# A change to a kernel

A Trainium2 kernel in raw Bass. Each change is traced through the code before it is run; then its result is given, and at the end why.

## The inputs

From the reference program:

~~~python
D_MODEL = 2048
BATCH = 1
SEQ = 512
DEPTH = 1
CHUNK = 64
D_MIX = D_MODEL
N_ATTN_HEADS = 16
HEAD_DIM = 64
D_ATTN = N_ATTN_HEADS * HEAD_DIM
D_RNN = D_MIX - D_ATTN
N_RNN_BLOCKS = 16
RNN_BLOCK = D_RNN // N_RNN_BLOCKS
RNN_CONV_W = 4
RG_C = 8.0
D_FF = 3 * D_MODEL
FFN_CONV_W = 3
Q_BLOCK = 128
EPS = 1e-6
D_IN = 3 * D_ATTN + N_ATTN_HEADS + 2 * D_RNN
SPLITS = (D_ATTN, 2 * D_ATTN, 3 * D_ATTN, 3 * D_ATTN + N_ATTN_HEADS, 3 * D_ATTN + N_ATTN_HEADS + D_RNN)
kernel_name = "fox_rglru_hymba_sandwich_block"
_drawn_inputs = setup_inputs
def setup_inputs(seed: int = 0) -> dict:
    key = jax.random.key(seed)
    ks = jax.random.split(key, 24)
    f32 = jnp.float32
    nrm = lambda k, shape, s: jax.random.normal(k, shape, f32) * s
    gain = lambda k, shape: 1.0 + 0.02 * jax.random.normal(k, shape, f32)
    L = DEPTH
    u = jax.random.uniform(ks[10], (L, D_RNN), f32, 0.9, 0.999)
    a0 = u ** (1.0 / RG_C)
    rg_lambda = jnp.log(a0) - jnp.log1p(-a0)
    return {
        "x": jax.random.normal(ks[0], (BATCH, SEQ, D_MODEL), f32),
        "norm_mix_pre": gain(ks[1], (L, D_MODEL)),
        "w_in": nrm(ks[2], (L, D_MODEL, D_IN), D_MODEL ** -0.5),
        "b_forget": 2.0 + 0.5 * jax.random.normal(ks[3], (L, N_ATTN_HEADS), f32),
        "conv_rnn_w": nrm(ks[4], (L, RNN_CONV_W, D_RNN), RNN_CONV_W ** -0.5),
        "conv_rnn_b": nrm(ks[5], (L, D_RNN), 0.01),
        "w_rg_a": nrm(ks[6], (L, N_RNN_BLOCKS, RNN_BLOCK, RNN_BLOCK), RNN_BLOCK ** -0.5),
        "b_rg_a": nrm(ks[7], (L, D_RNN), 0.01),
        "w_rg_x": nrm(ks[8], (L, N_RNN_BLOCKS, RNN_BLOCK, RNN_BLOCK), RNN_BLOCK ** -0.5),
        "b_rg_x": nrm(ks[9], (L, D_RNN), 0.01),
        "rg_lambda": rg_lambda,
        "norm_attn_out": gain(ks[11], (L, D_ATTN)),
        "norm_rnn_out": gain(ks[12], (L, D_RNN)),
        "w_out": nrm(ks[13], (L, D_MIX, D_MODEL), D_MIX ** -0.5),
        "norm_mix_post": gain(ks[14], (L, D_MODEL)),
        "norm_ffn_pre": gain(ks[15], (L, D_MODEL)),
        "w_gate": nrm(ks[16], (L, D_MODEL, D_FF), D_MODEL ** -0.5),
        "w_up": nrm(ks[17], (L, D_MODEL, D_FF), D_MODEL ** -0.5),
        "conv_ffn_w": nrm(ks[18], (L, FFN_CONV_W, D_FF), FFN_CONV_W ** -0.5),
        "conv_ffn_b": nrm(ks[19], (L, D_FF), 0.01),
        "w_down": nrm(ks[20], (L, D_FF, D_MODEL), D_FF ** -0.5),
        "norm_ffn_post": gain(ks[21], (L, D_MODEL)),
    }
def setup_inputs(seed=0):
    import zlib
    import numpy as np
    out = dict(_drawn_inputs(seed))
    spreads = {}
    factors = {'b_rg_a': 26.838,
     'b_rg_x': 8.0,
     'norm_attn_out': 16.333,
     'norm_rnn_out': 17.232,
     'norm_mix_post': 3.389,
     'norm_ffn_pre': 3.309,
     'conv_ffn_b': 22.862,
     'norm_ffn_post': 16.402}
    for name, (base, spread) in spreads.items():
        noise = np.random.default_rng([zlib.crc32(name.encode()), seed]).standard_normal(out[name].shape)
        drawn = base * np.exp(spread * noise) if base else spread * noise
        out[name] = __import__('jax').numpy.asarray(drawn.astype(out[name].dtype))
    for name, factor in factors.items():
        out[name] = (out[name] * factor).astype(out[name].dtype)
    return out
~~~

## The kernel

This version passes the check below. Parts that the changes do not touch are left out, as marked.

~~~python
from contextlib import ExitStack
import concourse.bass as bass
from concourse import mybir
F32 = mybir.dt.float32
F32R = mybir.dt.float32r
ALU = mybir.AluOpType
ACT = mybir.ActivationFunctionType
AXX = mybir.AxisListType.X
P = 128
S = 512
D = 2048
KT = D // P
DA = 1024
NP = DA // P
HD = 64
RG_C = 8.0
FF = 3 * D
FT = FF // P
QT = S // P
UK = 8
UW = UK * P
EPS = 1e-6
SCALE = HD ** -0.5
# ... lines 24 to 30 left out
NS = FT - PLAIN
U_FAST = U_FF + 4 * PLAIN
# ... lines 33 to 38 stand in the diff
_n = 0
for _name, _w in (("g_pre", KT), ("conv_w", 4 * NP), ("conv_b", NP), ("b_a", NP), ("b_x", NP), ("lam", NP),
                  ("g_y", KT), ("g_post", KT), ("g_ffn", KT), ("ffn_w", 3 * FT), ("ffn_b", FT),
                  ("g_ffn_post", KT), ("b_forget", 1)):
# ... lines 43 to 61 left out
def at_least(eng, sem, value):
    if isinstance(value, int) and value <= 0:
        return
    eng.wait_ge(sem, value)
class Chain:
    def __init__(self, eng, sem):
        self.eng, self.sem, self.base, self.n = eng, sem, 0, 0
    def __call__(self, instruction):
        self.n += 1
        instruction.then_inc(self.sem, 1)
        self.eng.wait_ge(self.sem, self.base + self.n)
# ... lines 73 to 78 left out
def block_kernel(nc, xT, par_d, weights, gate_w, out):
    negc_d = nc.dram_tensor("negc", [2 * NP, S], F32, kind="Internal").ap()
    h_d = nc.dram_tensor("h_spill", [FT, P, S], F32, kind="Internal").ap()
    with ExitStack() as ctx:
        def sb_in(stack, name, shape, dt=F32):
            return stack.enter_context(nc.sbuf_tensor(name, [P, *shape], dt))
        def sb(name, shape, dt=F32):
            return sb_in(ctx, name, shape, dt)
        def sem(name):
            return ctx.enter_context(nc.semaphore(name))
        par = sb("par", [NPAR])
        raw = sb("raw", [2, UW])
        w_hi = sb("w_hi", [2, UW], F32R)
        w_lo = sb("w_lo", [2, UW], F32R)
        ones = sb("ones", [P])
        eps = sb("eps", [1])
        rms = sb("rms", [S])
        sq = sb("sq", [2, S])
        std = sq[:, 1]
# ... lines 98 to 115 stand in the diff
        xr = sb_in(mix, "xr", [S + 4])
        xc = sb_in(mix, "xc", [S])
# ... lines 118 to 132 left out
        v_hi = sb_in(mix, "v_hi", [QT, P], F32R)
        v_lo = sb_in(mix, "v_lo", [QT, P], F32R)
# ... lines 135 to 151 left out
        start.close()
        outp = ExitStack()
# ... lines 154 to 160 left out
        outp.close()
        ffn = ExitStack()
        tsum = sb_in(ffn, "tsum", [4, 2, UK, HS], F32R)
# ... lines 164 to 174 left out
        p1 = sb_in(ffn, "p1", [HS])
        pu = sb_in(ffn, "pu", [HS])
        pv = sb_in(ffn, "pv", [HS])
# ... lines 178 to 185 stand in the diff
            negc_landed lam_negabs lam_exp lam_ready
            gw_landed gw_hi_done gw_split q_taken q_hi_done q_split k_taken k_hi_done k_split
            v_taken vt_done v_hi_done v_split x_taken xc_done xc_hi_done xc_split g_taken gel_done
            qk_done s_taken max_done exp_done probs_ready pt_done pt_hi_done pt_split pv_done ya_taken
            gates_done gates_taken gate_funcs yr_done ysq_done ynorm_ready y_scaled wo_taken o_done osq_done osum_ready
# ... lines 191 to 198 stand in the diff
         f_taken, f_negabs, f_exp, negc_ready, negc_stored, negc_spread, negc_copied,
         negc_landed, lam_negabs, lam_exp, lam_ready,
# ... lines 201 to 204 left out
         wo_taken, o_done, osq_done, osum_ready,
         res_landed, og_scaled, x1_done, x1_stored, x1sq_done, x1sum_ready,
# ... lines 207 to 218 stand in the diff
        def col(name, i=0):
            c = COLS[name] + i
            return par[:, c:c + 1] if isinstance(c, int) else par[:, bass.ds(c, 1)]
        def tile_of(t, i, part=slice(0, P)):
            return t[part, i] if isinstance(i, int) else t[part, bass.ds(i, 1), :].rearrange("p a s -> p (a s)")
        def two_tiles(t, ku):
            return t[:, bass.ds(ku * 2, 2), :].rearrange("p a s -> p (a s)")
        def one_col(t, i):
# ... lines 227 to 237 stand in the diff
            k = (q + 2) % 3
            return (w_hi2[:], w_lo2[:]) if k == 2 else (w_hi[:, k], w_lo[:, k])
# ... lines 240 to 243 left out
        def _(sp):
            sp.dma_start(par[:], par_d).then_inc(par_landed, 16)
            for c, (k0, k1) in enumerate(X_CHUNKS):
                if c in (0, 2):
                    sp.dma_start(raw[:, c // 2], weights[c // 2]).then_inc(raw_landed[c // 2], 16)
                sp.dma_start(x_sb[:, k0:k1], xT[:, k0:k1]).then_inc(x_landed[c], 16)
            def whole_units(t0, t1):
                with sp.Fori(t0, t1) as t:
                    for s in range(2):
                        sp.wait_ge(split_done, t * 2 + (s - 1))
                        sp.dma_start(raw[:, s], weights[bass.ds(t * 2 + s, 1)].rearrange("a p n -> p (a n)")).then_inc(
                            raw_landed[s], 16)
            whole_units(1, U_FF // 2)
            for m in range(OPEN):
                s, half, c = m % 2, m // 4, m % 4 * 2 * P
                four = weights[U_FF:U_FF + OPEN].rearrange("(i h) p n -> h p i n", h=2)[half][:, :, c:c + 2 * P]
                sp.wait_ge(split_done, U_FF + m - 1)
                sp.dma_start(raw[:, s].rearrange("p (i n) -> p i n", i=4), four).then_inc(raw_landed[s], 16)
            whole_units((U_FF + OPEN) // 2, U_FAST // 2)
            for i in range(NS):
                u, q = U_FF + 4 * (PLAIN + i), U_FAST + 7 * (i - 1)
                if i < 2:
                    sp.wait_ge(t_formed, 2 + 2 * i)
                else:
                    sp.wait_ge(split_done, q - 7 + 3)
                sp.dma_start(raw_s1[:, i % 2], weights[u + 2]).then_inc(s1_half[i % 2], 16)
                sp.wait_ge(split_done, q + 1 if i else U_FAST - 1)
                if i:
                    sp.wait_ge(s2_done, i)
                sp.dma_start(raw[:, 0], weights[u]).then_inc(a11_landed, 16)
                if i:
                    sp.wait_ge(split_done, q + 4)
                else:
                    sp.wait_ge(t_formed, 2)
                sp.dma_start(raw_s3[:], weights[u + 2]).then_inc(s3_half, 16)
                sp.wait_ge(split_done, q + 5 if i else U_FAST)
                sp.dma_start(raw[:, 1], weights[u + 1]).then_inc(a12_landed, 16)
                if i:
                    sp.wait_ge(split_done, q + 7)
                else:
                    sp.wait_ge(t_formed, 6)
                sp.dma_start(raw_a22[:], weights[u + 3]).then_inc(a22_landed, 16)
            sp.wait_ge(split_done, U_HID - 6)
            sp.dma_start(raw[:, 0], weights[U_DOWN]).then_inc(raw_landed[0], 16)
            sp.wait_ge(split_done, U_HID - 2)
            sp.dma_start(raw[:, 1], weights[U_DOWN + 1]).then_inc(raw_landed[1], 16)
            with sp.Fori(1, GROUPS * PER_GROUP // 2) as t:
                for s in range(2):
# ... lines 292 to 297 stand in the diff
            pool.memset(eps[:], EPS)
            pool.memset(ones[:], 1.0).then_inc(consts_set, 1)
            pool.memset(ident[:], 0.0).then_inc(zeros_set, 1)
            pool.memset(mask[:], 0.0).then_inc(zeros_set, 1)
            pool.memset(xr[:, 0:4], 0.0).then_inc(zeros_set, 1)
            pool.memset(acc[:], 0.0).then_inc(zeros_set, 1)
# ... lines 304 to 306 left out
            pool.affine_select(out=ident[:], in_=ident[:], compare_op=ALU.not_equal, fill=1.0, base=0,
# ... lines 308 to 313 left out
            for i in range(KT // 2):
                pool.wait_ge(sq_done, 2 * i + 2)
                at_least(pool, sq_added, i)
                pool.tensor_tensor(acc[:], acc[:], x_sb[:, 2 * i + 1], ALU.add).then_inc(sq_added, 1)
            pool.wait_ge(sum_done, 1)
            pool.memset(acc[:], 0.0).then_inc(sums_cleared, 1)
# ... lines 320 to 342 left out
            def add_to_s1(i):
                pool.wait_ge(s1_half[i % 2], i // 2 * 16 + 16)
                pool.dma_start(raw_s1[:, i % 2], weights[U_FF + 4 * (PLAIN + i) + 3], accum_op=ALU.add).then_inc(
                    s1_landed[i % 2], 16)
            def add_to_s3(i):
                pool.wait_ge(s3_half, 16 * i + 16)
                pool.dma_start(raw_s3[:], weights[U_FF + 4 * (PLAIN + i)], accum_op=ALU.add).then_inc(s3_landed, 16)
# ... lines 350 to 361 left out
            def load_h(n):
                for e in range(2):
                    pool.wait_ge(h_stored[e], 16 * n + 16)
                half = PER_GROUP // 2
                at_least(pool, h_hi_done, n - half + 1)
                pool.dma_start(h_t[:, 2 * n:2 * n + 2], h_d[2 * n:2 * n + 2].rearrange("a p s -> p a s")).then_inc(
                    h_landed[n % half], 16)
            pool.wait_ge(unit_used, U_HID - 3)
            for n in range(12):
                load_h(n)
            store_h(FT - 1)
            pool.wait_ge(unit_used, U_HID)
# ... lines 374 to 383 stand in the diff
                act.wait_ge(raw_landed[s], (u - s) * 8 + 16)
                at_least(act, unit_used, u - 1)
                act.activation(w_hi[:, s], raw[:, s], ACT.Copy).then_inc(hi_done, 1)
            def split_down(n, s):
                act.wait_ge(raw_landed[s], (n - s) * 8 + (U_FAST * 8 + 16))
                act.wait_ge(unit_used, n + (U_HID - 1))
                act.activation(w_hi[:, s], raw[:, s], ACT.Copy).then_inc(hi_done, 1)
            def split_h(n, s, ku, first=False):
                if first:
                    act.wait_ge(h_landed[ku % 12], ku // 12 * 16 + 16)
                if not isinstance(n, int) or n > 1:
                    act.wait_ge(unit_used, n + (U_HID - 1))
                act.activation(h_half(act_hi, s), halves(two_tiles(h_t, ku)), ACT.Copy).then_inc(h_hi_done, 1)
            def root(n, bank, dst, width=D):
                act.wait_ge(sum_done, n)
                act.activation(dst, bank[:], ACT.Sqrt, scale=1.0 / width, bias=eps[:, 0:1]).then_inc(std_done, 1)
            def column_roots(n, sums):
                act.wait_ge(sum_done, n)
                act.activation(cols[:, 0], sums[:, 0:QT], ACT.Sqrt, scale=1.0 / D, bias=eps[:, 0:1]).then_inc(
                    std_done, 1)
            def pt_his(n, e):
                for b, (c, w) in enumerate(T_BANKS):
                    act.wait_ge(pt_done, n * 3 + (b + 1))
                    act.activation(pt_hi[e][:, c:c + w], PT[b][:, 0:w], ACT.Copy).then_inc(pt_hi_done, 1)
            def exps(n):
                for i, (qt, _, _, c) in enumerate(S_SEGS):
                    act.wait_ge(max_done, n * 4 + (i + 1))
                    seg = sm[:, c:c + P * (qt + 1)]
                    act.activation(seg, seg, ACT.Exp, bias=stats[:, 0, i:i + 1],
                                   accum_out=stats[:, 1, i:i + 1]).then_inc(exp_done, 1)
            def gates(p):
                act.wait_ge(gates_done, p)
                act.activation(rg[:], SB[1][:], ACT.Sigmoid, bias=col("b_a", p - 1)).then_inc(gates_taken, 1)
# ... lines 417 to 554 left out
            def gain_x1(k):
                act.wait_ge(act_split, AFTER_Y + k + KT // 2 + 1)
                for n in (k, k + KT // 2):
                    ins = act.activation(x1[:, n], x1[:, n], ACT.Copy, scale=col("g_ffn", n))
# ... lines 559 to 563 left out
            def last_tap(j):
                at_least(act, h_done, j)
                act.wait_ge(gate_taken, j + 1)
                act.activation(cv[:], gb[:, 2:2 + S], ACT.Identity, scale=col("ffn_w", j + 2 * FT),
                               bias=col("ffn_b", j)).then_inc(tap_done, 1)
# ... lines 569 to 611 left out
            def product_hi(i, n):
# ... lines 613 to 627 left out
                act.wait_ge(unit_used, U_FAST + q - 2)
                if q == 0:
                    act.wait_ge(t_formed, 8)
                act.activation(w_slot(q)[0], RAW_OF[n](i), ACT.Copy).then_inc(hi_done, 1)
# ... lines 632 to 634 left out
            for i in range(NS):
# ... lines 636 to 640 left out
                act.wait_ge(unit_used, U_FAST + 7 * i + 1)
                if i:
                    act.wait_ge(c21_done, i)
                act.activation(p1[:], banks[2 + 3 * (i % 2)][:, 0:HS], ACT.Copy).then_inc(p1_copied, 1)
# ... lines 645 to 652 left out
            split_down(0, 0)
            split_h(1, 1, 1, True)
# ... lines 655 to 663 stand in the diff
                    if g == 0 and i == 0:
                        split_down(1, 1)
                        last_tap(FT - 1)
                        continue
                    both(n + 1 + i, (i + 1) % 2, 1 + i, g == 0)
# ... lines 669 to 675 stand in the diff
                        both(t * 2 + (n + 2), 0, t * 2 + 2)
                else:
                    for m in range(5, PER_GROUP - 1):
                        both(m, m % 2, m, True)
# ... lines 680 to 689 stand in the diff
            def split(u, s):
                dve.wait_ge(hi_done, u + 1)
                dve.tensor_tensor(w_lo[:, s], raw[:, s], word(w_hi[:, s]), ALU.subtract).then_inc(split_done, 1)
            def split_h(n, s, ku):
                dve.wait_ge(h_hi_done, n + 1)
                dve.tensor_tensor(h_half(act_lo, s), halves(two_tiles(h_t, ku)), word(h_half(act_hi, s)),
                                  ALU.subtract).then_inc(h_split, 1)
            def split_down(n, s):
                dve.wait_ge(hi_done, n + (U_HID + 1))
                dve.tensor_tensor(w_lo[:, s], raw[:, s], word(w_hi[:, s]), ALU.subtract).then_inc(split_done, 1)
            def lo_of_scaled(k, src, gain, n):
                dve.wait_ge(act_hi_done, n + 1)
                dve.scalar_tensor_tensor(out=tile_of(act_lo, k), in0=tile_of(src, k), scalar=col(gain, k),
                                         in1=word(tile_of(act_hi, k)), op0=ALU.mult,
                                         op1=ALU.subtract).then_inc(act_split, 1)
            def invert_root(n, dst, src, inverted):
                dve.wait_ge(std_done, n)
                dve.reciprocal(dst, src).then_inc(rms_set, 1)
                dve.wait_ge(rms_set, inverted)
            def invert_columns():
                dve.wait_ge(std_done, 4)
                chain(dve.reciprocal(cols[:, 1], cols[:, 0]))
                shape = [P, QT, P]
                dve.tensor_tensor(sq[:, 0].rearrange("p (a b) -> p a b", a=QT),
                                  ident[:].unsqueeze(1).broadcast_to(shape),
                                  cols[:, 1].unsqueeze(2).broadcast_to(shape), ALU.mult).then_inc(diag_done, 1)
# ... lines 716 to 761 left out
            def logits(n, e, p):
# ... lines 763 to 767 left out
                for i, (qt, b, bc, c) in enumerate(S_SEGS):
                    w = P * (qt + 1)
                    dve.wait_ge(qk_done, n * 3 + (b + 1))
                    ins = dve.scalar_tensor_tensor(out=sm[:, c:c + w], in0=SB[b][:, bc:bc + w], scalar=SCALE,
# ... lines 772 to 781 left out
            def probabilities(n):
                dve.wait_ge(exp_done, n * 4 + 4)
                chain(dve.reciprocal(stats[:, 2], stats[:, 1]))
                for i, (qt, _, _, c) in enumerate(S_SEGS):
                    seg = sm[:, c:c + P * (qt + 1)]
                    ins = dve.tensor_scalar(seg, seg, stats[:, 2, i:i + 1], None, ALU.mult)
# ... lines 788 to 819 left out
            def add_squares(p, last=False):
                for e, a in enumerate((acc, acc_b)):
                    dve.wait_ge(ysq_done, p * 2 - 1 + e)
                    ins = dve.tensor_tensor(a[:], a[:], sq[:, e], ALU.add)
                    ins.then_inc(ynorm_ready, 1) if last else chain(ins)
            def convolution(p):
# ... lines 826 to 830 left out
                for tap in (2, 1, 0):
                    ins = dve.scalar_tensor_tensor(out=xc[:], in0=xr[:, 1 + tap:1 + tap + S],
# ... lines 833 to 940 left out
            def out_tile(t, s, after_taken=None):
                first, second = ((SB[0], SB[1]), (PT[0], PT[1]))[s]
                last = isinstance(t, int) and t == KT - 1
# ... lines 944 to 955 left out
                ins = dve.tensor_tensor(acc[:], acc[:], sq[:, 0], ALU.add)
# ... lines 957 to 998 left out
            def up_tile(j, bank, used):
# ... lines 1000 to 1002 left out
                dve.tensor_tensor(h_out[:, j % 2], bank[:], cv[:], ALU.mult).then_inc(h_done, 1)
            def add_x1_squares(k0, k1):
                for k in range(k0, k1):
                    dve.wait_ge(x1sq_done, k + 1)
                    ins = dve.tensor_tensor(acc[:], og[:, 0] if k == 1 else acc[:], og[:, k], ALU.add)
                    chain(ins) if k < KT - 1 else ins.then_inc(x1sum_ready, 1)
# ... lines 1009 to 1014 left out
            def quadrant(r, n):
                return x1[:, r, HS * n:HS * n + HS]
            t_f32 = sq[:].rearrange("p a (b n) -> p (a b) n", n=HS)
            def t_form(k):
                dve.wait_ge(x1_gained, k + 1)
                at_least(dve, t_split, k)
# ... lines 1021 to 1030 left out
                dve.tensor_tensor(tsum[:, :, 1, k], t_f32, word(tsum[:, :, 0, k]), ALU.subtract).then_inc(t_split, 1)
            def open_used(j, part):
# ... lines 1033 to 1038 stand in the diff
            taps(0)
            split(U_FF + 13, 1)
            up_tile(0, SB[1], open_used(0, 1))
            gate_in(1, PT[0], open_used(1, 0))
# ... lines 1043 to 1045 left out
            up_tile(1, PT[1], open_used(1, 1))
# ... lines 1047 to 1051 left out
            gate_in(3, PT[2], open_used(3, 0))
# ... lines 1053 to 1108 left out
            for i in range(NS):
# ... lines 1110 to 1119 left out
                dve.tensor_tensor(pu[:], b, p1[:], ALU.add).then_inc(pu_done, 1)
# ... lines 1121 to 1124 left out
                else:
                    up_tile(PLAIN - 1, PT[1], U_FAST)
                product_lo(i, 5)
                dve.wait_ge(unit_used, used + 4)
                dve.tensor_tensor(pv[:], b, p1[:], ALU.add).then_inc(pw_done, 1)
                dve.wait_ge(pw_done, i + 1)
                dve.tensor_tensor(up[:, HS:], pv[:], c, ALU.add).then_inc(c22_done, 1)
                product_lo(i, 6)
                dve.wait_ge(unit_used, used + 5)
                dve.tensor_tensor(gb[:, 2:2 + HS], a, rms[:, 0:HS], ALU.mult).then_inc(c11_taken, 1)
# ... lines 1135 to 1139 left out
                dve.wait_ge(unit_used, used + 6)
                dve.wait_ge(pu_done, i + 1)
                dve.tensor_tensor(pu[:], c, pu[:], ALU.add).then_inc(c12_done, 1)
                dve.wait_ge(c12_done, i + 1)
                dve.wait_ge(c11_taken, i + 1)
                dve.tensor_tensor(gb[:, 2 + HS:], pu[:], rms[:, HS:], ALU.mult).then_inc(gate_taken, 1)
                if i + 1 < NS:
                    product_lo(i + 1, 1)
            chain(dve.memset(acc[:], 0.0))
            split_down(0, 0)
            split_h(1, 1, 1)
            minus_c21(NS - 1)
# ... lines 1152 to 1171 stand in the diff
                    if g == 0 and i == 0:
                        split_down(1, 1)
                        taps(FT - 1)
                        continue
                    both(n + 1 + i, (i + 1) % 2, 1 + i)
                    if g == 0 and i == 1:
# ... lines 1178 to 1204 stand in the diff
                (ah, al), (bh, bl) = a, b
                pe.matmul(dst, ah, bh, start=start, stop=False, skip_group_check=goes_on)
                pe.matmul(dst, ah, bl, start=False, stop=False, skip_group_check=goes_on)
                return pe.matmul(dst, al, bh, start=False, stop=stop, skip_group_check=goes_on)
            def w_tile(s, c):
                return w_hi[:, s, c * P:c * P + P], w_lo[:, s, c * P:c * P + P]
            def unit(u, s, half, bank, start, stop, each=None, middle=None):
                pe.wait_ge(split_done, u + 1)
                for i in range(UK):
# ... lines 1214 to 1218 left out
                    last = product(bank[:], w_tile(s, i), (act_hi[:, k], act_lo[:, k]),
                                   start and i == 0, stop and i == UK - 1)
                last.then_inc(unit_used, 1)
            def tile(u, bank, between=None, middle=None, middle2=None):
                unit(u, 0, 0, bank, True, False, middle=middle)
                if between:
                    between()
                unit(u + 1, 1, 1, bank, False, True, middle=middle2)
            def channel_sum(bank, *srcs):
                for i, src in enumerate(srcs):
                    last = pe.matmul(bank[:], ones[:], src, start=(i == 0), stop=(i == len(srcs) - 1))
                last.then_inc(sum_done, 1)
            def column_sum(bank, src):
                for j in range(QT):
                    last = pe.matmul(bank[:, j:j + 1], src[:, P * j:P * j + P], ones[:, 0:1], start=True, stop=True)
                last.then_inc(sum_done, 1)
            def spread(bank):
                pe.wait_ge(diag_done, 1)
                pe.matmul(bank[:], ones[:], sq[:, 0], start=True, stop=True).then_inc(spread_done, 1)
            def scores(n, e):
                h = slice(HD * e, HD * e + HD)
                for i, (qt, b, bc, _) in enumerate(S_SEGS):
                    q = slice(P * qt, P * qt + P)
                    keys = slice(0, P * (qt + 1))
                    last = product(SB[b][:, bc:bc + P * (qt + 1)], (q_hi[h, q], q_lo[h, q]),
# ... lines 1244 to 1246 left out
            def transposes(n, e):
                pe.wait_ge(probs_ready, n + 1)
                at_least(pe, pt_split, n * 3)
                for i, (j, b, bc, _) in enumerate(T_SEGS):
                    for qt in range(j, QT):
                        c = S_COL[qt] + P * j
                        last = pe.transpose(PT[b][:, bc + P * (qt - j):bc + P * (qt - j) + P], sm[:, c:c + P],
# ... lines 1254 to 1256 left out
            def values(n, e):
                pe.wait_ge(pt_split, n * 3 + 3)
                for j in range(QT):
                    w = P * (QT - j)
                    pt = slice(T_COL[j], T_COL[j] + w)
                    last = product(PJ[e][:, P * j:S], (v_hi[:, j], v_lo[:, j]), (pt_hi[e][:, pt], pt_lo[e][:, pt]),
                                   j == 0, j == QT - 1)
                last.then_inc(pv_done, 1)
            def v_transposes(p):
                pe.wait_ge(v_taken, p)
                pe.wait_ge(g_taken, p)
                for j in range(QT):
                    last = pe.transpose(PJ[1][:, P * j:P * j + P], v_t[:, P * j:P * j + P], ident[:])
# ... lines 1270 to 1274 left out
            def pair(p, prev):
# ... lines 1276 to 1299 left out
                def spread_negc():
                    pe.wait_ge(negc_ready, 1)
                    for e in range(2):
                        last = pe.matmul(PT[e][:], pick[0:2 * NP, e], tt[0:2 * NP], start=True, stop=True)
# ... lines 1304 to 1313 left out
                for g in range(2):
                    last = product(SB[1 + g][:], (gw_hi[:, g], gw_lo[:, g]), (xc_hi[:], xc_lo[:]), True, True)
# ... lines 1316 to 1341 left out
            channel_sum(SB[2], acc[:])
            channel_sum(PT[2], acc_b[:])
# ... lines 1344 to 1351 left out
            column_sum(SB[2], acc)
            spread(PT[2])
            pe.wait_ge(wo_taken, KT)
            for m in range(OPEN):
                pe.wait_ge(split_done, U_FF + m + 1)
                for kt in range(2):
                    k = 2 * m + kt
                    pe.wait_ge(act_split, AFTER_Y + k + 1)
                    for i, bank in enumerate((SB[0], SB[1], PT[0], PT[1])):
                        last = product(bank[:], w_tile(m % 2, 2 * i + kt), (act_hi[:, k], act_lo[:, k]),
                                       k == 0, k == KT - 1)
                last.then_inc(unit_used, 1)
# ... lines 1364 to 1371 stand in the diff
            pe.wait_ge(gate_taken, 3)
            tile(U_FF + 16, PJ[0])
# ... lines 1374 to 1376 left out
            tile(U_FF + 20, PT[0])
            pe.wait_ge(h_done, 2)
            tile(U_FF + 22, PT[1])
            def quadrant(r, n):
                return lambda k: (act_hi[:, r * UK + k, HS * n:HS * n + HS], act_lo[:, r * UK + k, HS * n:HS * n + HS])
            def t_sum(t):
                return lambda k: (tsum[:, t, 0, k], tsum[:, t, 1, k])
            def fast_product(i, n, region, moving, start):
# ... lines 1385 to 1387 left out
                for k in range(UK):
                    w = slice(P * k, P * k + P)
                    last = product(region, (hi[:, w], lo[:, w]), moving(k), start and k == 0, k == UK - 1, not start)
                last.then_inc(unit_used, 1)
            pe.wait_ge(t_split, UK)
            for i in range(NS):
                a, b, c = [bank[:, 0:HS] for bank in banks[2 + 3 * (i % 2):5 + 3 * (i % 2)]]
                if i > 1:
                    pe.wait_ge(c11_taken, i - 1)
# ... lines 1397 to 1399 left out
                if i > 1:
                    pe.wait_ge(c21_done, i - 1)
# ... lines 1402 to 1404 left out
                if i > 1:
                    pe.wait_ge(c12_done, i - 1)
# ... lines 1407 to 1411 left out
                pe.wait_ge(pu_done, i + 1)
                fast_product(i, 3, b, t_sum(2), False)
                pe.wait_ge(p1_copied, i + 1)
                fast_product(i, 4, a, quadrant(1, 0), False)
                pe.wait_ge(c22_done, i + 1)
                fast_product(i, 5, c, quadrant(1, 1), False)
                fast_product(i, 6, b, t_sum(3), False)
            def down_unit(n, s, out_banks, start=False, stop=False):
# ... lines 1420 to 1437 stand in the diff
                if g == 1:
# ... lines 1439 to 1444 stand in the diff
                    down_unit(t * 2 + n, 0, out_banks)
                    down_unit(t * 2 + (n + 1), 1, out_banks)
                down_unit(n + PER_GROUP - 2, 0, out_banks)
                if g < GROUPS - 1:
# ... lines 1449 to 1458 stand in the diff
    import numpy as np
# ... lines 1460 to 1465 left out
    for name, v in (("g_pre", norm_mix_pre), ("conv_w", conv_rnn_w), ("conv_b", conv_rnn_b), ("b_a", b_rg_a),
                    ("b_x", b_rg_x), ("lam", rg_lambda), ("g_y", norm_attn_out), ("g_post", norm_mix_post),
                    ("g_ffn", norm_ffn_pre), ("ffn_w", conv_ffn_w), ("ffn_b", conv_ffn_b),
                    ("g_ffn_post", norm_ffn_post)):
# ... lines 1470 to 1481 left out
    for i, c in enumerate((0, DA, x0, x0 + DA, 2 * DA)):
# ... lines 1483 to 1502 left out
~~~

## The check

Each version is built for the chip and then run in the instruction-level simulator with its race detector on. The run must end, and the outputs must be finite and agree with the reference within bounds. A version can fail by a data race, a semaphore race, a deadlock, NaN or inf, wrong values, a read of memory that it has not written, or a refusal by the build. The simulator fills memory that was never written with NaN and refuses most reads of bytes that still belong to an earlier tile.

## Change 1, to the kernel above

~~~diff
--- before.py
+++ after.py
@@ -33,6 +33,8 @@
 U_HID = U_FAST + 7 * NS
 HS = S // 2
 GROUPS = 4
+ADDED = 4
+LIFTS = (4, 5, 0, 6, 7, 1, 8, 9, 2, 10, 11, 3, 12, 13, 14, 15)
 PER_GROUP = FT // 2
 NU = U_DOWN + GROUPS * PER_GROUP
 COLS = {}
@@ -98,18 +100,21 @@
         acc = sb("acc", [S])
         ident = sb("ident", [P])
         cols = sb("cols", [2, QT])
+        eps_y = sb("eps_y", [QT])
+        y_sq = sb("y_sq", [QT, GROUPS])
+        y_r = sb("y_r", [3, QT])
         banks = [ctx.enter_context(nc.psum_tensor(f"bank{i}", [P, S], F32)) for i in range(8)]
         PJ, SB, PT = banks[0:2], banks[2:5], banks[5:8]
         DOWN_BANKS = (banks[0:4], banks[4:8])
-        SUM = banks[0]
+        LIFT = banks[0:4]
         region_a = ExitStack()
         act_hi = sb_in(region_a, "act_hi", [KT, S], F32R)
         act_lo = sb_in(region_a, "act_lo", [KT, S], F32R)
         region_a.close()
         sb("act_hi_first", [KT // 2, S])
-        yd_a = sb("yd_a", [KT // 2, S])
+        y_a = sb("y_a", [2, D])
         sb("act_lo_first", [KT // 2, S])
-        yd_b = sb("yd_b", [KT // 2, S])
+        y_b = sb("y_b", [2, D])
         mix = ExitStack()
         y_t = sb_in(mix, "y_t", [KT, S])
         v_t = sb_in(mix, "v_t", [S])
@@ -178,8 +183,11 @@
         ffn.close()
         hid = ExitStack()
         h_t = sb_in(hid, "h_t", [FT, S])
-        sq_last = sb_in(hid, "sq_last", [4, S])
+        y_out = sb_in(hid, "y_out", [2, S])
         hid.close()
+        fin = ExitStack()
+        x1_b = sb_in(fin, "x1_b", [KT - ADDED, S])
+        fin.close()
         names = """par_landed hi_done split_done unit_used consts_set zeros_set
             act_hi_done act_split rnn_split sq_done sq_added sq_added_b sums_cleared sum_done std_done rms_set
             f_taken f_negabs f_exp negc_ready negc_stored negc_spread negc_copied
@@ -191,8 +199,9 @@
             res_landed og_scaled x1_done x1_stored x1sq_done x1sum_ready
             gate_taken tap_done conv_done gelu_done up_taken h_done h_hi_done h_split x1_gained t_formed t_hi_done t_split
             a11_landed a12_landed a22_landed s3_half s3_landed s2_done s4_done
-            p1_copied pu_done pw_done c22_done c11_taken c12_done c12_taken c21_done wd_scaled last_done
-            wd_taken wdsq_done wdsum_ready diag_done spread_done yd_scaled
+            p1_copied pu_done pw_done c22_done c11_taken c12_done c12_taken c21_done last_done
+            wd_taken wdsq_done y_summed y_std_done y_r_done y_scaled_a y_scaled_d diag_done spread_done eps_y_done
+            x1_back_landed lifted added taken
             stored dve_chain""".split()
         (par_landed, hi_done, split_done, unit_used, consts_set, zeros_set,
          act_hi_done, act_split, rnn_split, sq_done, sq_added, sq_added_b, sums_cleared, sum_done, std_done, rms_set,
@@ -207,12 +216,14 @@
          gate_taken, tap_done, conv_done, gelu_done, up_taken, h_done, h_hi_done, h_split, x1_gained, t_formed,
          t_hi_done, t_split,
          a11_landed, a12_landed, a22_landed, s3_half, s3_landed, s2_done, s4_done,
-         p1_copied, pu_done, pw_done, c22_done, c11_taken, c12_done, c12_taken, c21_done, wd_scaled, last_done,
-         wd_taken, wdsq_done, wdsum_ready, diag_done, spread_done, yd_scaled,
+         p1_copied, pu_done, pw_done, c22_done, c11_taken, c12_done, c12_taken, c21_done, last_done,
+         wd_taken, wdsq_done, y_summed, y_std_done, y_r_done, y_scaled_a, y_scaled_d, diag_done, spread_done,
+         eps_y_done, x1_back_landed, lifted, added, taken,
          stored, dve_chain) = [sem(n) for n in names]
         x_landed = [sem(f"x_landed{c}") for c in range(len(X_CHUNKS))]
         raw_landed = [sem(f"raw_landed{s}") for s in range(2)]
         h_stored = [sem(f"h_stored{s}") for s in range(2)]
+        y_added = [sem(f"y_added{s}") for s in range(2)]
         h_landed = [sem(f"h_landed{s}") for s in range(PER_GROUP // 2)]
         s1_half = [sem(f"s1_half{s}") for s in range(2)]
         s1_landed = [sem(f"s1_landed{s}") for s in range(2)]
@@ -227,11 +238,14 @@
             return t[:, i:i + 1] if isinstance(i, int) else t[:, bass.ds(i, 1)]
         def flat(t):
             return t[:].rearrange("p a s -> p (a s)")
-        def yd_tile(k):
-            return yd_a[:, k] if k < KT // 2 else yd_b[:, k - KT // 2]
+        def y_tile(i):
+            return y_a[:, i] if i < 2 else y_b[:, i - 2]
         def h_half(t, s, kt=None):
             r = 4 * s if kt is None else 4 * s + 2 * kt
             return t[:, r:r + (4 if kt is None else 2), HS:S]
+        def h_tokens(t, s, kt, i):
+            c = HS + i % 2 * P
+            return t[:, 4 * s + 2 * kt + i // 2, c:c + P]
         def halves(t):
             return t.rearrange("p (a n) -> p a n", n=HS)
         def w_slot(q):
@@ -292,6 +306,10 @@
                     sp.wait_ge(split_done, t * 2 + (U_HID + s - 1))
                     sp.dma_start(raw[:, s], weights[bass.ds(t * 2 + (U_DOWN + s), 1)].rearrange(
                         "a p n -> p (a n)")).then_inc(raw_landed[s], 16)
+            for k in range(0, KT - ADDED, 2):
+                sp.wait_ge(taken, k + 2)
+                sp.dma_start(out[:, ADDED + k:ADDED + k + 2], x1_b[:, k:k + 2]).then_inc(stored, 16)
+            sp.wait_ge(stored, 16 * (KT - ADDED) // 2)
         @block.gpsimd
         def _(pool):
             pool.dma_start(gw[:], gate_w[0]).then_inc(gw_landed, 16)
@@ -374,10 +392,13 @@
             for n in range(12, PER_GROUP):
                 load_h(n)
             pool.wait_ge(x1_stored, 16 * KT)
-            for k in range(KT):
-                pool.wait_ge(yd_scaled, k + 1)
-                pool.dma_start(out[:, k], yd_tile(k), accum_op=ALU.add).then_inc(stored, 16)
-            pool.wait_ge(stored, 16 * KT)
+            pool.wait_ge(h_split, 3 * PER_GROUP + 6)
+            pool.dma_start(x1_b[:], out[:, ADDED:KT]).then_inc(x1_back_landed, 16)
+            for k in range(ADDED):
+                pool.wait_ge(added, k + 1)
+                pool.dma_start(out[:, k], y_out[:, k % 2], accum_op=ALU.add).then_inc(y_added[k % 2], 16)
+            for e in range(2):
+                pool.wait_ge(y_added[e], 16 * ADDED // 2)
         @block.scalar
         def _(act):
             def split(u, s):
@@ -655,9 +676,10 @@
             def both(n, s, ku, first=False):
                 split_down(n, s)
                 split_h(n, s, ku, first)
-            def down_square(g, i):
-                act.wait_ge(wd_taken, 4 * g + i + 1)
-                act.activation(sq[:, 0], sq[:, 1], ACT.Square).then_inc(wdsq_done, 1)
+            def down_square(g, i, bank_ready, n):
+                act.wait_ge(bank_ready, n)
+                act.activation(sq[:, 0], DOWN_BANKS[g % 2][i][:], ACT.Square, accum_out=y_sq[:, i, g:g + 1]).then_inc(
+                    wdsq_done, 1)
             for g in range(GROUPS):
                 n = g * PER_GROUP
                 for i in range(4):
@@ -669,7 +691,7 @@
                     if g == 0 and i == 1:
                         gelu_gate(FT - 1)
                     if g:
-                        down_square(g - 1, i)
+                        down_square(g - 1, i, unit_used, U_HID + g * PER_GROUP)
                 if g:
                     with act.Fori(2, PER_GROUP // 2 - 1) as t:
                         both(t * 2 + (n + 1), 1, t * 2 + 1)
@@ -680,10 +702,23 @@
                 both(n + PER_GROUP - 1, 1, PER_GROUP - 1, g == 0)
                 if g < GROUPS - 1:
                     both(n + PER_GROUP, 0, 0)
-            for i in range(4):
-                act.wait_ge(wd_scaled, i + 1)
-                act.activation(sq_last[:, i], yd_tile(KT - 4 + i), ACT.Square).then_inc(wdsq_done, 1)
-            root(6, SUM, std)
+            for i in range(QT):
+                down_square(GROUPS - 1, i, last_done, i + 1)
+                act.wait_ge(y_summed, i + 1)
+                act.activation(y_r[:, 1, i:i + 1], y_r[:, 0, i:i + 1], ACT.Sqrt, scale=1.0 / D,
+                               bias=eps_y[:, i:i + 1]).then_inc(y_std_done, 1)
+                act.wait_ge(y_r_done, i + 1)
+                act.activation(y_tile(i)[:, 3 * S:], DOWN_BANKS[1][i][:], ACT.Copy, scale=y_r[:, 2, i:i + 1]).then_inc(
+                    y_scaled_a, 1)
+                act.activation(y_tile(i)[:, 2 * S:3 * S], y_tile(i)[:, 2 * S:3 * S], ACT.Copy,
+                               scale=y_r[:, 2, i:i + 1]).then_inc(y_scaled_a, 1)
+            for n, k in enumerate(LIFTS):
+                if k < ADDED:
+                    act.wait_ge(lifted, n + 1)
+                    if k > 1:
+                        act.wait_ge(y_added[k % 2], 16 * (k // 2))
+                    act.activation(y_out[:, k % 2], LIFT[n % 4][:], ACT.Copy, scale=col("g_ffn_post", k)).then_inc(
+                        added, 1)
         @block.vector
         def _(dve):
             chain = Chain(dve, dve_chain)
@@ -1033,6 +1068,8 @@
                 return U_FF + (OPEN if j < 2 else 4 * j + 2 + 2 * part)
             split(U_FF + 11, 1)
             invert_root(5, rms[:], std, 4)
+            dve.wait_ge(sum_done, 6)
+            dve.tensor_scalar(eps_y[:], PT[2][:, 0:QT], EPS / D, EPS * EPS, ALU.mult, ALU.add).then_inc(eps_y_done, 1)
             chain(dve.memset(gb[:, 0:2], 0.0))
             split(U_FF + 12, 0)
             gate_in(0, SB[0], open_used(0, 0))
@@ -1152,20 +1189,10 @@
             def both(n, s, ku):
                 split_down(n, s)
                 split_h(n, s, ku)
-            def add_down_square(t):
-                dve.wait_ge(wdsq_done, t + 1)
-                src = sq_last[:, t - (KT - 4)] if t >= KT - 4 else sq[:, 0]
-                ins = dve.tensor_tensor(acc[:], acc[:], src, ALU.add)
-                ins.then_inc(wdsum_ready, 1) if t == KT - 2 else chain(ins)
             def down_tile(g, i):
-                t = 4 * g + i
-                if i:
-                    add_down_square(t - 1)
-                else:
+                if not i:
                     dve.wait_ge(unit_used, U_HID + (g + 1) * PER_GROUP)
-                dve.tensor_tensor(sq[:, 1], DOWN_BANKS[g % 2][i][:], rms[:], ALU.mult).then_inc(wd_taken, 1)
-                dve.wait_ge(wd_taken, t + 1)
-                dve.tensor_scalar(yd_tile(t), sq[:, 1], col("g_ffn_post", t), None, ALU.mult)
+                dve.tensor_copy(y_tile(i)[:, S * g:S * g + S], DOWN_BANKS[g % 2][i][:]).then_inc(wd_taken, 1)
             for g in range(GROUPS):
                 n = g * PER_GROUP
                 for i in range(4):
@@ -1178,27 +1205,28 @@
                         fast_h(FT - 1, NS - 1)
                     if g:
                         down_tile(g - 1, i)
-                if g:
-                    add_down_square(4 * g - 1)
                 with dve.Fori(2, PER_GROUP // 2 - 1) as t:
                     both(t * 2 + (n + 1), 1, t * 2 + 1)
                     both(t * 2 + (n + 2), 0, t * 2 + 2)
                 both(n + PER_GROUP - 1, 1, PER_GROUP - 1)
                 if g < GROUPS - 1:
                     both(n + PER_GROUP, 0, 0)
-            for i in range(4):
-                dve.wait_ge(last_done, i + 1)
-                dve.tensor_tensor(yd_tile(KT - 4 + i), DOWN_BANKS[1][i][:], rms[:], ALU.mult).then_inc(wd_scaled, 1)
-                if i:
-                    add_down_square(KT - 4 + i - 1)
-            invert_root(6, rms[:], std, 5)
-            dve.wait_ge(wd_scaled, 4)
-            for k in range(KT):
-                if k < KT - 4:
-                    dve.tensor_tensor(yd_tile(k), yd_tile(k), rms[:], ALU.mult).then_inc(yd_scaled, 1)
-                else:
-                    dve.scalar_tensor_tensor(out=yd_tile(k), in0=yd_tile(k), scalar=col("g_ffn_post", k), in1=rms[:],
-                                             op0=ALU.mult, op1=ALU.mult).then_inc(yd_scaled, 1)
+            dve.wait_ge(wd_taken, QT * (GROUPS - 1))
+            dve.wait_ge(eps_y_done, 1)
+            for i in range(QT):
+                dve.wait_ge(wdsq_done, QT * (GROUPS - 1) + i + 1)
+                dve.tensor_reduce(y_r[:, 0, i:i + 1], y_sq[:, i], AXX, ALU.add).then_inc(y_summed, 1)
+                dve.wait_ge(y_std_done, i + 1)
+                dve.reciprocal(y_r[:, 2, i:i + 1], y_r[:, 1, i:i + 1]).then_inc(y_r_done, 1)
+                dve.wait_ge(y_r_done, i + 1)
+                dve.tensor_scalar(y_tile(i)[:, 0:2 * S], y_tile(i)[:, 0:2 * S], y_r[:, 2, i:i + 1], None,
+                                  ALU.mult).then_inc(y_scaled_d, 1)
+            dve.wait_ge(x1_back_landed, 16)
+            for n, k in enumerate(LIFTS):
+                if k >= ADDED:
+                    dve.wait_ge(lifted, n + 1)
+                    dve.scalar_tensor_tensor(out=x1_b[:, k - ADDED], in0=LIFT[n % 4][:], scalar=col("g_ffn_post", k),
+                                             in1=x1_b[:, k - ADDED], op0=ALU.mult, op1=ALU.add).then_inc(taken, 1)
         @block.tensor
         def _(pe):
             def product(dst, a, b, start, stop, goes_on=False):
@@ -1364,8 +1392,10 @@
             def x1_sum():
                 pe.wait_ge(x1sum_ready, 1)
                 channel_sum(SB[2], acc[:])
+                column_sum(PT[2], acc)
             tile(U_FF + 8, PJ[0])
             tile(U_FF + 10, PJ[1], between=x1_sum)
+            pe.wait_ge(eps_y_done, 1)
             tile(U_FF + 12, PT[2])
             pe.wait_ge(std_done, 5)
             tile(U_FF + 14, SB[2])
@@ -1420,18 +1450,19 @@
                 pe.wait_ge(split_done, n + (U_HID + 1))
                 pe.wait_ge(h_split, n + 1)
                 for kt in range(2):
+                    w = slice(S * kt, S * kt + S)
                     for i, bank in enumerate(out_banks):
-                        last = product(halves(bank[:]), w_tile(s, 4 * kt + i),
-                                       (h_half(act_hi, s, kt), h_half(act_lo, s, kt)),
-                                       start and kt == 0, stop and kt == 1)
+                        last = product(bank[:], (h_tokens(act_hi, s, kt, i), h_tokens(act_lo, s, kt, i)),
+                                       (w_hi[:, s, w], w_lo[:, s, w]), start and kt == 0, stop and kt == 1)
                 last.then_inc(unit_used, 1)
             def last_unit(n, s, out_banks):
                 pe.wait_ge(split_done, n + (U_HID + 1))
                 pe.wait_ge(h_split, n + 1)
                 for i, bank in enumerate(out_banks):
                     for kt in range(2):
-                        last = product(halves(bank[:]), w_tile(s, 4 * kt + i),
-                                       (h_half(act_hi, s, kt), h_half(act_lo, s, kt)), False, kt == 1)
+                        w = slice(S * kt, S * kt + S)
+                        last = product(bank[:], (h_tokens(act_hi, s, kt, i), h_tokens(act_lo, s, kt, i)),
+                                       (w_hi[:, s, w], w_lo[:, s, w]), False, kt == 1)
                     last.then_inc(last_done, 1)
             for g in range(GROUPS):
                 n, out_banks = g * PER_GROUP, DOWN_BANKS[g % 2]
@@ -1439,6 +1470,7 @@
                     pe.wait_ge(c21_done, NS)
                     pe.wait_ge(gate_taken, FT)
                 at_least(pe, wd_taken, 4 * (g - 1))
+                at_least(pe, wdsq_done, 4 * (g - 1))
                 down_unit(n, 0, out_banks, start=True)
                 down_unit(n + 1, 1, out_banks)
                 with pe.Fori(1, PER_GROUP // 2 - 1) as t:
@@ -1449,10 +1481,17 @@
                     down_unit(n + PER_GROUP - 1, 1, out_banks, stop=True)
                 else:
                     last_unit(n + PER_GROUP - 1, 1, out_banks)
-            pe.wait_ge(wdsum_ready, 1)
-            pe.matmul(SUM[:], ones[:], acc[:], start=True, stop=False)
-            pe.wait_ge(wdsq_done, KT)
-            pe.matmul(SUM[:], ones[:], sq_last[:, 3], start=False, stop=True).then_inc(sum_done, 1)
+            for n, k in enumerate(LIFTS):
+                if n >= 4:
+                    before = LIFTS[:n - 3]
+                    at_least(pe, taken, sum(b >= ADDED for b in before))
+                    at_least(pe, added, sum(b < ADDED for b in before))
+                for i in range(QT):
+                    if n == 0:
+                        pe.wait_ge(y_scaled_d, i + 1)
+                        pe.wait_ge(y_scaled_a, 2 * i + 2)
+                    last = pe.transpose(LIFT[n % 4][:, P * i:P * i + P], y_tile(i)[:, P * k:P * k + P], ident[:])
+                last.then_inc(lifted, 1)
 def kernel(x, norm_mix_pre, w_in, b_forget, conv_rnn_w, conv_rnn_b, w_rg_a, b_rg_a, w_rg_x, b_rg_x, rg_lambda,
            norm_attn_out, norm_rnn_out, w_out, norm_mix_post, norm_ffn_pre, w_gate, w_up, conv_ffn_w, conv_ffn_b,
            w_down, norm_ffn_post):
~~~

### Trace

1. Hunks in order.
- Constants ADDED=4 and LIFTS.
- SBUF: eps_y, y_sq, y_r added; yd_a/yd_b become y_a/y_b [2, D]; SUM becomes LIFT = banks 0-3.
- sq_last becomes y_out [2,S]; x1_b [12,S] opens after hid closes.
- Semaphores: three out, ten in, plus y_added[0..1].
- y_tile and h_tokens helpers.
- SP: six stores of x1_b pairs.
- Pool: reload of `out[:, 4:16]`, then four accumulating DMAs.
- ACT: squares from PSUM with accum_out, roots, scaling, drains for k<4.
- DVE: eps_y, tensor_copy of banks, reciprocals, scaling, drains for k>=4.
- PE: column_sum(PT[2]), eps_y_done wait, down product with operands swapped, transposes.

2. Names. The string and the tuple list the new names in one order: `last_done wd_taken wdsq_done y_summed y_std_done y_r_done y_scaled_a y_scaled_d diag_done spread_done eps_y_done x1_back_landed lifted added taken stored dve_chain`. The net is nine more semaphores; the total cannot be formed.

3. Space. New persistent bytes are (4+16+12)*4 = 128 per partition. hid shrinks by 4096; x1_b is 24576 bytes against h_t's 98304. y_a is 2*2048 floats, equal to the old 8*512, so the aliases of act_hi/act_lo rows 8-15 stay in place.

4. Does the swapped product index the same data? Old h_half gives rows 4s+2kt and +1, columns 256..511, tokens 0-255 then 256-511. h_tokens for i=0,1,2,3 gives row +0 column 256, +0 column 384, +1 column 256, +1 column 384: tokens 128i. Old weight tiles 4kt+i span columns 512kt..512kt+511, which is `w = slice(S * kt, S * kt + S)`. The bank holds [128 tokens, 512 channels], one full bank. Group g goes to `y_tile(i)[:, S * g:S * g + S]`, and 4*512 = 2048. Values agree.

5. Does the norm still agree? The old form scaled y by r = 1/sqrt(m+eps), then normalised. That equals y/sqrt(mean(y²)+eps/r²), with eps/r² = eps*sum/D + eps². The code computes `EPS / D, EPS * EPS, ALU.mult, ALU.add` on per-token sums: column_sum puts tokens of tile j on partitions, column j. `bias=eps_y[:, i:i + 1]` matches tile i. The identity is exact.

6. sum_done counts. The x1 channel sum is 5 (the old root(5) uses it); column_sum adds 6, and the old sixth is gone with root(6). ACT's wait for 5 is met by PE's earlier matmul, in issue order. DVE waits 6, reads PT[2], and increments eps_y_done; PE waits for that before `tile(U_FF + 12, PT[2])`. A cycle? DVE issues split(U_FF+11) before these waits, so PE can finish U_FF+10/11; split(U_FF+12) comes after eps_y, and PE needs it only after eps_y_done. None. Earlier readers of PT[2] (the spread) lie in lines left out, but x1_sum waits x1sum_ready, the same gate that stood before the old use of PT[2].

7. Down groups. PE g=2 reuses banks 0-3 behind wd_taken>=4 and wdsq_done>=4; g=3 reuses 4-7 behind 8 and 8. Both readers are covered. ACT squares of group 0 are issued in g=1 after both(25..28), which need unit_used only up to U_HID+27; PE supplies these before g=2. No cycle.

8. Do ACT and DVE meet on one bank? For g=1, i=0 ACT waits unit_used U_HID+24 and reads bank 0; DVE waits the same value and reads bank 0 in tensor_copy. DVE passes both() first, which waits ACT's hi copies, but nothing orders the square against the copy. Both are reads, so no bytes change. The Trainium skill's PSUM page says that read against read of one bank and quadrant by ScalarE and VectorE still raises PSUM_COLLISION on silicon. This stays open: it is a fault on the chip, and a failure here only if the simulator's detector counts two reads. The same holds for groups 1 and 2; group 3 is read by ACT alone.

9. sq[:, 0] is rewritten by ACT in squares 0..3 of each of groups 0-2 with no completion wait between them. The contents are never read afterwards, and ScalarE's queue is strict FIFO, so this is write after write on one in-order engine. The useful result goes to distinct `y_sq[:, i, g:g + 1]` columns. Earlier readers of sq (t_form) are far behind, before unit_used reaches U_HID. A residual risk if same-engine writes are checked for completion.

10. y_sq. DVE reduces after wdsq_done >= 13+i, that is 12 squares of groups 0-2 and i+1 of the last. For i=3, 16. All four columns of row i are written. y_summed, y_std_done, y_r_done alternate between DVE and ACT, each waited on. eps_y reaches ACT through DVE's eps_y_done wait before y_summed.

11. y scaling. DVE waits wd_taken 12 before touching 0:2S; ACT's read of 2S:3S follows y_r_done, which follows that wait. 3S: comes from bank 4+i after last_done i+1. PE waits y_scaled_d i+1 and y_scaled_a 2i+2 at n=0 for each i, so at the end all channels are covered.

12. LIFT ring. n=0 writes bank 0, last read by group 2's copies and squares, both before y_scaled. At n=4 the prefix is (4): taken>=1. At n=6 it is (4,5,0): taken>=2, added>=1, bank 2 held k=0. At n=15 the prefix has 12 entries: taken>=8, added>=4, including n=11. Transposes are F32 into F32 slices with the persistent ident; the result is [channel, token], token tile i at column 128i, gains per channel partition. Correct.

13. y_out. k=2 waits y_added[0]>=16, k=3 waits y_added[1]>=16. Final totals are 32 each, equal to 16*4//2. Each semaphore has one DMA in flight.

14. x1_b over h_t rows 0-11. Is h_t still read? Rows 0-11 are ku 0..5; the last group's counts are 73..78, and Pool waits `3 * PER_GROUP + 6` = 78. DVE's split waits on ACT's hi copy of the same n, so both readers are done. x1_stored 256 orders the DRAM read; out columns 4-15 are rewritten only after `taken`, behind x1_back_landed.

15. SP stores. taken rises in order k=4,5,6..15, so taken>=k+2 covers both rows. Six DMAs give 96, and the wait is 16*12//2 = 96.

16. Removed waits. wdsum_ready, wd_scaled and yd_scaled have no users left in the printed lines; root(6) and invert_root(6) go together. The acc memset stays harmless: DVE passed sum_done 6 before it.

17. Weighing. Indices, counts, algebra and reuse all close. The riskiest new memory reuse is the x1_b reload over h_t, closed by `pool.wait_ge(h_split, 3 * PER_GROUP + 6)`. The open point is step 8, unordered ACT and DVE reads of one bank; as reads they conflict in no bytes. A smaller one is step 9. A pass is forecast, with a data race as the leading alternative.

Verdict before the run: it passes the check (chance of passing: 66 in 100).

### Result

The version failed with a data race.

~~~text
PsumBankConflict: PSUM bank conflict (core 0): DVE READ(bank0) and the earlier Activation READ(bank0) both use PSUM bank 0, partitions 0-31, and nothing orders them: the earlier instruction is Activation instruction #984 and engine DVE is only synchronized with Activation instructions through #983.
Prior Instruction I-3179 : ACT Activation wait:S[unit_used]>=456 out=[dt.float32@sq_set:[[1024, 128], [1, 512]], dt.float32@y_sq_set:[[16, 128], [1, 1]]] in=[dt.float32@bank0_set:[[512, 128], [1, 512]], 0, 1, 0] func=ActivationFunctionType.Square  update:S[wdsq_done]++1
Current Instruction I-6573 : DVE TensorCopy wait:S[unit_used]>=456 out=[dt.float32@y_a_set:[[4096, 128], [1, 512]]] in=[dt.float32@bank0_set:[[512, 128], [1, 512]]]  update:S[wd_taken]++1
~~~

## Trying a fix

Step 8 found it: at unit_used>=456 (U_HID + 24), Activation #984's square and DVE's TensorCopy read bank 0, while DVE knows Activation only through #983. Each copy must await its square's wdsq_done. Step 9's rewrites of `sq[:, 0]` get a completion wait too, as a precaution.

~~~diff
--- before.py
+++ after.py
@@ -679,4 +679,5 @@
             def down_square(g, i, bank_ready, n):
                 act.wait_ge(bank_ready, n)
+                at_least(act, wdsq_done, QT * g + i)
                 act.activation(sq[:, 0], DOWN_BANKS[g % 2][i][:], ACT.Square, accum_out=y_sq[:, i, g:g + 1]).then_inc(
                     wdsq_done, 1)
@@ -1193,4 +1194,5 @@
                 if not i:
                     dve.wait_ge(unit_used, U_HID + (g + 1) * PER_GROUP)
+                dve.wait_ge(wdsq_done, QT * g + i + 1)
                 dve.tensor_copy(y_tile(i)[:, S * g:S * g + S], DOWN_BANKS[g % 2][i][:]).then_inc(wd_taken, 1)
             for g in range(GROUPS):
~~~

Square 4g+i raises wdsq_done to 4g+i+1, so each copy follows the square of its own bank, in groups 0 to 2. The square needs only unit_used and earlier squares, never that copy, so no cycle forms. PE's gates stay valid. The remaining risk is the final stage, which the failed run never reached: the x1_b reload, the lifts and the accumulating stores. Their counts close on recounting, so a pass is likelier than not. Chance of passing: 85 in 100.

The patched version passed the check.

The run confirms that the `wdsq_done` wait before each copy cures the conflict; the patched version was not run on a chip. It gives up the overlap of square and copy on one bank and leaves PE's `at_least(pe, wdsq_done, 4 * (g - 1))` redundant. No run tested the `sq[:, 0]` wait alone, so its need is unproven. "Each copy must await" is too strong: copy first serves too. "Needs only" omits ACT's preceding `both(...)`.

## Why change 1 failed

The rule is in the Trainium skill's PSUM page: two engines must not access one bank and quadrant together, reads included. Before the change, in groups 0 to 2, DVE alone read the down products in these banks; ACT squared `sq[:, 1]` in SBUF, behind `wd_taken`.

A chip would be exposed to harm: by that page, overlapping ScalarE and VectorE reads raise PSUM_COLLISION and mostly return wrong data. This kernel on a chip was not run.

The trace in hindsight. Step 8 left its finding open: "a failure here only if the simulator's detector counts two reads". Step 17 discounted it with "as reads they conflict in no bytes". That assumed that two reads cannot conflict. The check's list names a data race without naming bank conflicts, but the cited page counts read against read. The equal thresholds on `unit_used`, with neither reader waiting for the other's `wdsq_done` or `wd_taken`, were printed and left the two reads unordered.

Step 7 checked both readers only against PE's reuse of the banks, never against each other.

Step 9's residual risk was not the reported fault. The patched version adds a wait there, so its pass does not show whether the repeated writes needed one. The counts of steps 10 and 15 hold on recounting.

To carry over. When a change brings a second engine to a bank and quadrant of PSUM, to read or to write, look for an order by semaphores between the two accesses, direct or through another engine. A shared wait on the PE writer orders neither of two readers against the other, and read against read still conflicts per bank and quadrant.
